# A change to a kernel

A Trainium2 kernel in Tile. Each change is traced through the code before it is run; then its result is given, and at the end why.

## The inputs

From the reference program:

~~~python
D_MODEL = 1024
BATCH = 1
SEQ = 1024
DEPTH = 1
DEC_BATCH = 8
DEC_SEQ = 1
PAST_LEN = 8192
PAGE_SIZE = 128
D_CONV = D_MODEL // 2
CONF_KERNEL = 31
N_HEADS = 8
HEAD_K = 128
HEAD_V = 128
QK_DIM = N_HEADS * HEAD_K
V_DIM = N_HEADS * HEAD_V
QKV_DIM = 2 * QK_DIM + V_DIM
SHORT_CONV = 4
CHUNK = 64
D_FF = 4 * D_MODEL
N_MOD = 6
EPS = 1e-6
IN_SIZES = (2 * D_CONV, QKV_DIM, V_DIM, N_HEADS, N_HEADS, D_MODEL, D_MODEL)
IN_OFFSETS = tuple(int(o) for o in np.cumsum(IN_SIZES)[:-1])
D_IN = int(sum(IN_SIZES))
kernel_name = 'hybrid_conformer_gdn_step'
_first_inputs = setup_inputs
_narrow_inputs = setup_inputs
~~~

The reference program's inputs, by name, type and shape:

~~~text
x_prompt: float32 [1, 1024, 1024]
x_sample: float32 [8, 1, 1024]
c_prompt: float32 [1, 1024]
c_sample: float32 [8, 1024]
state_conf_conv: float32 [1, 8, 30, 512]
state_qkv_conv: float32 [1, 8, 3, 3072]
state_delta: float32 [1, 8, 8, 128, 128]
w_ada: float32 [1, 1024, 6144]
b_ada: float32 [1, 6144]
norm1_w: float32 [1, 1024]
w_in: float32 [1, 1024, 7184]
conf_dw_w: float32 [1, 31, 512]
conf_dw_b: float32 [1, 512]
conf_ln_w: float32 [1, 512]
conf_ln_b: float32 [1, 512]
w_conf_out: float32 [1, 512, 1024]
gdn_conv_w: float32 [1, 4, 3072]
a_log: float32 [1, 8]
dt_bias: float32 [1, 8]
gdn_norm_w: float32 [1, 128]
w_gdn_out: float32 [1, 1024, 1024]
w_o: float32 [1, 1024, 1024]
norm2_w: float32 [1, 1024]
w_ff1: float32 [1, 1024, 4096]
w_ff2: float32 [1, 4096, 1024]
final_norm_w: float32 [1024]
~~~

## The kernel

This version passes the check below. Parts that the changes do not touch are left out, as marked.

~~~python
from contextlib import ExitStack
import heapq
import concourse.bass as bass
import concourse.tile as tile
from concourse import mybir
F32 = mybir.dt.float32
F32R = mybir.dt.float32r
AF = mybir.ActivationFunctionType
ALU = mybir.AluOpType
AX = mybir.AxisListType
PSUM = bass.MemoryType.PSUM
DRAM = bass.MemoryType.DRAM
D = 1024
S = 1024
B = 8
T = S + B
NG = T // 3
H = 8
C = 128
NC = S // C
DC = 512
KC = 31
DFF = 4096
EPS = 1e-6
SL = 1064
OFF = dict(u=0, ug=512, q=1024, k=2048, v=3072, z=4096, ba=5120, ga=5136, gb=6160)
def _tokens(side):
    out, grp = [], None
    for w in side.replace("(", " ( ").replace(")", " ) ").split():
        if w == "(":
            grp = []
        elif w == ")":
            out.append(grp)
            grp = None
        elif grp is not None:
            grp.append(w)
        else:
            out.append([w])
    return out
def _reshape(shape, pat, sizes):
    lhs, rhs = (_tokens(x) for x in pat.split("->"))
    dim = dict(sizes)
    for n, names in zip(shape, lhs):
        known, miss = 1, None
        for w in names:
            if w in dim:
                known *= dim[w]
# ... lines 48 to 58 left out
class Ref:
    def __init__(self, t, chain, box, shape):
        self.t, self.chain, self.box, self.shape = t, chain, box, shape
    def _ext(self, step, shape, box=None):
        return Ref(self.t, self.chain + (step,), box or self.box, shape)
    def __getitem__(self, idx):
        idx = idx if isinstance(idx, tuple) else (idx,)
        shape, box = [], []
        for i, n in enumerate(self.shape):
            x = idx[i] if i < len(idx) else slice(None)
            if isinstance(x, int):
                box.append((x, x + 1))
            else:
                a, b, _ = x.indices(n)
                shape.append(b - a)
                box.append((a, b))
        return self._ext(("[]", idx, {}), shape, None if self.chain else box)
    def rearrange(self, pat, **k):
        return self._ext(("rearrange", (pat,), k), _reshape(self.shape, pat, k))
    def bitcast(self, dt):
        return self._ext(("bitcast", (dt,), {}), self.shape)
    def unsqueeze(self, d):
        return self._ext(("unsqueeze", (d,), {}), self.shape[:d] + [1] + self.shape[d:])
    def to_broadcast(self, s):
        return self._ext(("to_broadcast", (s,), {}), list(s))
    def partition_broadcast(self, n):
        return self._ext(("partition_broadcast", (n,), {}), [n] + self.shape)
    def free(self):
        n = 1
        for x in self.shape[1:]:
            n *= x
        return n
    def real(self):
        ap = self.t.ap
        for name, a, k in self.chain:
            ap = ap[a] if name == "[]" else getattr(ap, name)(*a, **k)
        return ap
class Tile(Ref):
    def __init__(self, cls, shape, dtype, name):
        super().__init__(self, (), [(0, n) for n in shape], list(shape))
        self.cls, self.dtype, self.name = cls, dtype, name
        self.acc, self.left, self.ap, self.slot, self.end = [], 0, None, None, 0.0
class Op:
    __slots__ = ("alts", "prio", "idx", "tiles", "preds", "succs", "npred", "avail", "start", "eng", "fin", "table", "done")
ENG = ("PE", "ACT", "DVE", "POOL", "SP")
HOP = 0.2
TABLE = {AF.Exp: "exp", AF.Silu: "silu", AF.Tanh: "", AF.Sqrt: "sqrt"}
def _overlap(a, b):
    for (p, q), (r, s) in zip(a, b):
        if q <= r or s <= p:
            return False
    return True
class Plan:
    def __init__(self, tc, rings, caps):
        self.tc, self.nc = tc, tc.nc
        self.rings, self.caps = rings, caps
        self.ops, self.prio, self.grp = [], 0.0, None
        self.touch, self.after, self.last = (), (), None
        self.now = {e: 0.0 for e in ENG}
        self.slots = {r: {i: 0.0 for i in range(n)} for r, (_, n) in rings.items()}
        self.used = {}
        self.hw = {"PE": tc.nc.tensor, "ACT": tc.nc.scalar, "DVE": tc.nc.vector, "POOL": tc.nc.gpsimd, "SP": tc.nc.sync}
        self.dma = 0.0
        self.tab = None
        self.n = 0
        self.late = {}
    def tile(self, cls, shape, name, dtype=F32):
        return Tile(cls, shape, dtype, name)
    def cost(self, eng, m, args, kw, refs, out):
        if m == "dma_start":
            n = 4
            for x in next((r.shape for r in refs if r.t.cls != "dram"), [128, 768]):
                n *= x
            return n / 345e3
        if eng == "PE":
            if m == "transpose":
                return max(0.107, args[0].free() / 1200.0) if args[0].shape[0] > 32 else 0.03
            rhs, n = kw["rhs"], kw["rhs"].free()
            if rhs.t.dtype == F32R:
                return max(n / 2400.0 + 0.003, 0.06)
            k = kw["lhsT"].shape[0]
            return max(4 * n / 2400.0, 0.214) if k > 64 else (0.08 if k > 32 else 0.034)
        n = out.free()
        if m in ("tensor_reduce", "tensor_tensor_reduce"):
            n = max(r.free() for r in refs)
        if eng == "ACT":
            return 0.05 + n / 1130.0 + (0.13 if kw.get("accum_out") is not None else 0.0)
        if eng == "DVE":
            fast = m in ("tensor_scalar", "tensor_copy", "memset") and all(r.t.cls not in ("mm", "x", "s") for r in refs)
            if m == "reciprocal":
                return 0.1 + n * 5.0 / 960
            return 0.13 + n / (1920.0 if fast else 960.0)
        if m == "tensor_tensor" and ALU.pow in args:
            return 0.05 + 0.164 * n
        if m == "tensor_tensor":
            return 0.05 + n * 0.0022
        return 0.06 + n * 0.001 * (3.6 if m == "tensor_copy" and n < 512 else 1.0)
    def call(self, eng, m, args, kw):
        refs = [x for x in list(args) + list(kw.values()) if isinstance(x, Ref)]
        out = args[0] if args and isinstance(args[0], Ref) else kw.get("out")
        outs = [x for x in (out, kw.get("accum_out")) if isinstance(x, Ref)]
        return (m, args, kw), outs, refs, self.cost(eng, m, args, kw, refs, out), m
    def add(self, alts, reads, writes):
        op = Op()
        op.alts, op.prio, op.idx, op.done = alts, self.prio, self.n, False
        self.n += 1
        op.preds, op.succs, op.tiles, op.table = set(), [], [], None
# ... lines 166 to 171 left out
        for w, refs in ((False, reads), (True, writes)):
            for r in refs:
                for q, box, qw in r.t.acc:
                    if (w or qw) and q is not op and _overlap(box, r.box):
                        op.preds.add(q)
        for w, refs in ((False, reads), (True, writes)):
            for r in refs:
                if w:
                    r.t.acc = [x for x in r.t.acc if not all(c <= a and b <= d for (a, b), (c, d) in zip(x[1], r.box))]
                r.t.acc.append((op, r.box, w))
                if r.t not in seen:
# ... lines 183 to 190 left out
        self.touch = ()
        op.preds.update(self.after)
        self.after = ()
        self.last = op
        op.preds = [q for q in op.preds]
        self.ops.append(op)
        return op
    def rec(self, eng, m, args, kw):
        c, outs, refs, dur, _ = self.call(eng, m, args, kw)
        reads = [r for r in refs if not any(r is o for o in outs)]
        if self.grp is not None:
            g = self.grp
            g[0].append(c)
            g[1].extend(reads)
            g[2].extend(outs)
            g[3] += dur
            return None
        return self.add({eng: ([c], dur)}, reads, outs)
    def group(self, eng):
        plan = self
        class G:
            def __enter__(self):
                plan.grp = [[], [], [], 0.0]
            def __exit__(self, *a):
                g, plan.grp = plan.grp, None
                def uniq(refs):
                    res = {}
                    for r in refs:
                        res[(id(r.t), tuple(r.box))] = r
                    return list(res.values())
                plan.add({eng: (g[0], g[3])}, uniq(g[1]), uniq(g[2]))
        return G()
    def any(self, *calls):
        alts = {}
        for eng, m, args, kw in calls:
            c, outs, refs, dur, _ = self.call(eng, m, args, kw)
            alts[eng] = ([c], dur)
        return self.add(alts, [r for r in refs if not any(r is o for o in outs)], outs)
    def fits(self, op, t):
        need = {}
        for x in op.tiles:
            if x.slot is None and x.cls in self.caps:
                ring, cap = self.caps[x.cls]
                u = self.used.get(x.cls, 0) + need.get(x.cls, 0)
# ... lines 235 to 241 left out
        for r, k in byring.items():
            if sum(1 for f in self.slots[r].values() if f is not None and f <= t + 1e-9) < k:
                return False
        return True
    def place(self, op, t):
        for x in op.tiles:
            if x.slot is None:
                if x.cls in self.caps:
                    ring = self.caps[x.cls][0]
                    f, i = min((f, i) for i, f in self.slots[ring].items() if f is not None)
                    self.slots[ring][i] = None
                    x.slot = (ring, i)
                    self.used[x.cls] = self.used.get(x.cls, 0) + 1
                else:
                    x.slot = (x.cls, None)
    def run(self, name=""):
        ops, self.ops = self.ops, []
        for op in ops:
            op.preds = [q for q in op.preds]
            op.npred = sum(1 for q in op.preds if not q.done)
            for q in op.preds:
                if not q.done:
                    q.succs.append(op)
        cand = {e: [] for e in ENG}
        events = []
        seq = 0
        def ready(op):
            nonlocal seq
            op.avail = 0.0
            for q in op.preds:
                same = len(op.alts) == 1 and q.eng in op.alts and q.eng != "SP"
                op.avail = max(op.avail, q.fin + (0.0 if same else HOP))
            seq += 1
            heapq.heappush(events, (op.avail, seq, op))
        for op in ops:
            if op.npred == 0:
                ready(op)
        todo = len(ops)
        t = min(self.now.values())
        order = []
        while todo:
            while events and events[0][0] <= t + 1e-9:
                _, _, x = heapq.heappop(events)
                if isinstance(x, Op):
                    for e in x.alts:
                        cand[e].append(x)
            placed = False
            for e in ENG:
                if self.now[e] > t + 1e-9:
                    continue
                best, key = None, None
                dead = False
                for x in cand[e]:
                    if x.done:
                        dead = True
                        continue
                    k = x.prio
                    if e == "ACT" and x.table and self.tab and x.table != self.tab:
                        k += self.switch
                    k = (k, x.idx)
                    if (key is None or k < key) and self.fits(x, t):
                        if len(x.alts) > 1:
                            mine = t + x.alts[e][1]
                            if any(max(self.now[o], t) + x.alts[o][1] < mine - 1e-9 for o in x.alts if o != e):
                                continue
                        best, key = x, k
# ... lines 308 to 314 left out
                calls, dur = op.alts[e]
                op.eng, op.start, op.done = e, t, True
                if e == "ACT" and op.table and op.table != self.tab:
                    self.tab = op.table
                    dur += 1.28
                if calls[0][0] == "dma_start":
                    self.now[e] = t + (0.1 if e != "SP" else 0.5)
                    self.dma = max(self.dma, t + 0.6) + dur
                    op.fin = self.dma + 1.4
                else:
                    self.now[e] = op.fin = t + dur
                order.append(op)
                todo -= 1
                placed = True
                for x in op.tiles:
                    x.left -= 1
                    x.end = max(x.end, op.fin)
                    if x.left == 0 and x.slot[1] is not None:
                        self.slots[x.slot[0]][x.slot[1]] = x.end + HOP
                        seq += 1
                        heapq.heappush(events, (x.end + HOP, seq, x))
                        self.used[x.cls] -= 1
                for s in op.succs:
# ... lines 338 to 344 left out
            if not nxt:
                stuck = [(x.idx, x.prio, [(y.name, y.cls) for y in x.tiles if y.slot is None]) for e in ENG for x in cand[e]][:12]
                live = {}
                for x in ops:
                    if not x.done:
                        for y in x.tiles:
                            if y.slot is not None and y.left > 0 and y.cls in ("x", "mm", "s", "Tc", "w"):
                                live.setdefault((y.cls, y.name, id(y)), []).append(
                                    (x.idx, x.prio, list(x.alts), [c[0] for c in list(x.alts.values())[0][0]][:1], [(q.idx) for q in x.preds if not q.done], [(z.name, z.cls) for z in x.tiles if z.slot is None]))
                for k, v in live.items():
                    print(k, v[:2])
# ... lines 356 to 358 left out
        for op in sorted(order, key=lambda o: (o.start, o.idx)):
            for x in op.tiles:
                if x.ap is None:
                    ring, i = x.slot
                    pool = self.late.get((ring, i)) or (self.rings[ring][0] if i is not None else self.pools[ring])
                    x.ap = pool.tile(x.shape, x.dtype, name=x.name, tag=f"{ring}_{i}" if i is not None else f"{x.name}_{id(x)}", bufs=1)
# ... lines 365 to 369 left out
    def __init__(self, plan, name):
        self._p, self._n = plan, name
    def __getattr__(self, m):
        return lambda *a, **k: self._p.rec(self._n, m, a, k)
def hybrid(tc, I, O, stop=99):
    nc = tc.nc
    with ExitStack() as ctx:
        ctx.enter_context(tc.manual_schedule())
        def pool(name, space=None, st=ctx, **k):
            if space is not None:
                k["space"] = space
            return st.enter_context(tc.tile_pool(name=name, bufs=1, **k))
# ... lines 382 to 396 left out
        plan = Plan(tc, rings, caps)
        plan.pools = {"const": cst, "dram": dr}
        plan.switch = 60.0
        V, A, P, TE, SP = (Eng(plan, e) for e in ("DVE", "ACT", "POOL", "PE", "SP"))
        tl = plan.tile
        def const(shape, name, dt=F32):
            return tl("const", shape, name, dt)
        def bank(cls, name):
            return tl(cls, [128, 512], name)
        def copy(out, in_, engs=("ACT", "DVE")):
            plan.any(*[(e, "copy" if e == "ACT" else "tensor_copy", (out, in_), {}) for e in engs])
        def sub(out, a, b, engs=("POOL", "DVE")):
            plan.any(*[(e, "tensor_tensor", (out, a, b, ALU.subtract), {}) for e in engs])
        def f32(r):
            return r.bitcast(F32)
# ... lines 412 to 459 left out
        def ada_round(r):
            ps = bank("x", "ada")
            for k in range(8):
                for j in range(4):
                    wk = tl("raw", [128, 512], "wk")
                    SP.dma_start(wk, I["w_ada"][0, k * 128:(k + 1) * 128, r * 2048 + j * 512:r * 2048 + j * 512 + 512])
                    TE.matmul(ps[32 * j:32 * j + 32, :], lhsT=cT[:, k, :], rhs=wk, start=(k == 0), stop=(k == 7),
                              tile_position=(0, 32 * j))
            mo = tl("one", [128, 512], "mo")
            copy(mo, ps)
            ps2 = bank("x", "adaT")
            for c in range(4):
                TE.transpose(ps2[:, c * 128:(c + 1) * 128], mo[:, c * 128:(c + 1) * 128], ident)
            V.tensor_tensor(
                modT[:, 16 * r:16 * r + 16, :].rearrange("p (j c) b -> p j c b", c=4),
                ps2.rearrange("p (c j b) -> p j c b", c=4, j=4)[:, :, :, 0:9],
                bada[:, 16 * r:16 * r + 16].rearrange("p (j c) -> p j c", c=4).unsqueeze(3).to_broadcast([128, 4, 4, 9]),
                ALU.add)
# ... lines 478 to 518 left out
        plan.prio = 1
        for i in range(9):
            residual_T(i)
        plan.prio = 0
# ... lines 523 to 533 left out
        chain = [None]
        def wload(W, col, kt, dest=(), n=128, after=(), ahead=False):
            hi = tl("w", [128, kt, n], "whi", F32R)
            lo = tl("w", [128, kt, n], "wlo", F32R)
            step = 512 // n
            for k0 in range(0, kt, step):
                raw = tl("raw", [128, step, n], "raw")
                if k0 == 0:
                    plan.touch, plan.after = tuple(dest) + (() if ahead else (hi, lo)), tuple(after)
                else:
                    plan.after = (load,)
                SP.dma_start(raw, W[k0 * 128:(k0 + step) * 128, col:col + n].rearrange("(k p) n -> p k n", p=128))
                load = plan.last
                if k0 == 0:
                    plan.touch = (hi, lo)
                else:
                    plan.after = (split,)
                copy(hi[:, k0:k0 + step], raw, ("ACT",))
                split = plan.last
                sub(lo[:, k0:k0 + step], raw, f32(hi[:, k0:k0 + step]), ("POOL",))
            return hi, lo
        def mm(hi, lo, kt, xs, evac, M=128):
            for n in range(3):
                ps = bank("mm", "mm")
                first = None
                for k in range(kt):
                    xh, xl = xs(k)
                    with plan.group("PE"):
                        for i, (a, b) in enumerate(((hi, xh), (hi, xl), (lo, xh))):
                            TE.matmul(ps[0:M, 0:NG], lhsT=a[:, k, 0:M], rhs=b[:, n * NG:(n + 1) * NG],
                                      start=(k == 0 and i == 0), stop=(k == kt - 1 and i == 2))
                    first = first or plan.last
                    if n == 0 and k == 0:
                        chain[0] = plan.last
                plan.first = first
                evac(slice(n * NG, (n + 1) * NG), ps[0:M, 0:NG], n)
        def hx(k):
            return Hh[k], Hl[k]
# ... lines 572 to 577 left out
        V.tensor_tensor(bl, wba, f32(bh), ALU.subtract)
        bat = tl("gt", [128, T], "bat")
        mm(bh, bl, 8, hx, lambda ns, ps, n: V.tensor_copy(bat[0:16, ns], ps), M=16)
        pb = bank("x", "baT")
        for n in range(9):
# ... lines 583 to 593 left out
        V.tensor_scalar(beta, beta, 1.0, None, op0=ALU.add)
# ... lines 595 to 602 left out
        V.tensor_scalar(zz, ex, 2.0, None, op0=ALU.add)
# ... lines 604 to 609 left out
        V.scalar_tensor_tensor(ex, ex, 1.0, zz, op0=ALU.add, op1=ALU.mult)
        V.tensor_scalar(xa, xa, 0.0, None, op0=ALU.max)
        V.scalar_tensor_tensor(xa, ex, 2.0, xa, op0=ALU.mult, op1=ALU.add)
        eal = const([128, 8], "eal")
# ... lines 614 to 624 left out
        TE.transpose(pb[0:72, 0:128], gc.rearrange("p h n -> p (h n)"), ident)
        gTs = tl("one", [72, 128], "gTs")
        V.tensor_copy(gTs, pb[0:72, 0:128])
        scrG = tl("dram", [72, 128], "scrG")
        SP.dma_start(scrG, gTs)
        glb = tl("one", [128, 8, 9], "glb")
        SP.dma_start(glb, scrG[:, 127:128].rearrange("a o -> (a o)").partition_broadcast(128).rearrange("p (h n) -> p h n", n=9))
        egl = const([128, 8, 9], "egl")
        edec = const([128, 8, 9], "edec")
        A.activation(egl, glb, AF.Exp)
        V.tensor_tensor(edec, glb, gc, ALU.subtract)
        A.activation(edec, edec, AF.Exp)
        sab = const([8, 2, 8], "sab")
        A.activation(sab[:, 0, :], xa[0:8, :, 8], AF.Exp)
        V.tensor_copy(sab[:, 1, :], beta[0:8, :, 8])
        scrS = tl("dram", [8, 16], "scrS")
        SP.dma_start(scrS, sab.rearrange("b a h -> b (a h)"))
        abB = const([128, 8, 2, 8], "abB")
        SP.dma_start(abB, scrS.rearrange("b c -> (b c)").partition_broadcast(128).rearrange("p (b a h) -> p b a h", b=8, a=2))
        pk = const([128, 24, 11], "pk")
        spl = {c: [tl("dram", [128, T], f"sp_{c}{i}") for i in range(8)] for c in ("z", "ga", "gb")}
        aD = [tl("dram", [128, T], f"aD{i}") for i in range(4)]
        oTd = [tl("dram", [128, S], f"oTd{h}") for h in range(8)]
        Ub = [const([128, 4, 128], f"U{i}") for i in range(2)]
        for t in Ub:
            P.memset(t, 0.0)
        pk_last = [None]
        def qkv_tile(m, c, i):
            raw = tl("rawq", [128, SL], "rawq")
            hi, lo = wload(w_in, OFF[c] + 128 * i, 8, (raw,))
            P.memset(raw[:, 0:3], 0.0)
            mm(hi, lo, 8, hx, lambda ns, ps, n: copy(raw[:, 3 + ns.start:3 + ns.stop], ps, ("ACT",)))
            P.tensor_copy(pk[:, m, :], raw[:, S:S + 11])
            pk_last[0] = plan.last
            out = tl("qkv", [128, S], "qkv" + c)
            V.tensor_scalar(out, raw[:, 0:S], gcw[:, 0, m:m + 1], None, op0=ALU.mult)
            for j in range(1, 4):
                V.scalar_tensor_tensor(out, raw[:, j:j + S], gcw[:, j, m:m + 1], out, op0=ALU.mult, op1=ALU.add)
            A.activation(out, out, AF.Silu)
            return out
        NU = 4
        Sst = {}
        def tok_T(src, o, *dest):
            pb = bank("x", "tT")
            plan.touch = dest
            with plan.group("PE"):
                for j in range(4):
                    TE.transpose(pb[:, j * 128:(j + 1) * 128], src[:, o + j * 128:o + (j + 1) * 128], ident)
            return pb
        def u4(name):
            return tl(name, [128, 512], name)
        def r4(ap):
            return ap.rearrange("p (n c) -> p n c", c=128)
        def unit(h, hf, qT, kT, vT):
            o0 = hf * 512
            c0 = 4 * hf
            U = Ub[hf]
            Gb = u4("Gb")
# ... lines 683 to 710 left out
            for n2 in range(2):
                pbt = bank("x", "kq")
                plan.touch = (Am, att)
                pb = pbt.rearrange("p (n a c) -> p n a c", n=2, a=2)
                with plan.group("PE"):
                    for j in range(2):
                        cs = slice((2 * n2 + j) * 128, (2 * n2 + j + 1) * 128)
# ... lines 718 to 750 left out
            def flat(t):
                return t.rearrange("p u j -> p (u j)")
            Tt = tl("Tt", [128, NU, 32], "Tt")
            V.transpose(flat(Tt), flat(T32))
            W = NU * 32
# ... lines 756 to 799 left out
            W = NU * 64
# ... lines 801 to 805 left out
            pb = bank("s", "k64b")
            with plan.group("PE"):
                for n in range(NU):
                    TE.matmul(pb[64:128, n * 64:n * 64 + 64], lhsT=A4[0:64, n, 64:128], rhs=Ut[0:64, n * 64:n * 64 + 64],
                              start=True, stop=True, tile_position=(0, 64))
            copy(Ut[64:128], pb[64:128, 0:W])
            pb = bank("s", "k128")
            with plan.group("PE"):
                for n in range(NU):
                    TE.matmul(pb[0:64, n * 64:n * 64 + 64], lhsT=Ut[64:128, n * 64:n * 64 + 64], rhs=U[64:128, n, 64:128],
# ... lines 816 to 819 left out
            S_ = Sst.get(h)
            for n in range(4):
                cs = slice(n * 128, (n + 1) * 128)
                cn = c0 + n
                if S_ is None:
                    R = vtok[:, cs]
                else:
                    pw = bank("s", "pw")[:, 0:128]
                    TE.matmul(pw, lhsT=khT[:, cs], rhs=S_, start=True, stop=True)
                    R = tl("R", [128, 128], "R")
# ... lines 830 to 848 left out
                S_ = Sn
            Sst[h] = S_
            if hf == 1:
                SP.dma_start(O["new_delta_prompt"][0, 0, h], S_)
            sq = tl("s8", [128, 4], "sq")
# ... lines 854 to 863 left out
        def gate(c, i):
            func, scl = (AF.Silu, 1.0) if c == "z" else (AF.Tanh, 0.5)
            gt = tl("gt", [128, T], "gt")
            hi, lo = wload(w_in, OFF[c] + 128 * i, 8, (gt,))
            mm(hi, lo, 8, hx, lambda ns, ps, n: A.activation(gt[:, ns], ps, func, scale=scl))
            SP.dma_start(spl[c][i], gt)
        plan.prio = 60
        csr = tl("cs", [128, 2, 512], "csr")
        SP.dma_start(csr[0:120], I["state_conf_conv"][0].rearrange("(a b) t c -> (b t) a c", a=2))
        cstT = tl("cs", [128, 4, 8, 30], "cstT")
        for ip in range(2):
            pb = bank("x", "csT")
            for i in range(2):
                for a in range(2):
                    TE.transpose(pb[:, i * 240 + a * 120:i * 240 + a * 120 + 120],
                                 csr[0:120, a, (2 * ip + i) * 128:(2 * ip + i + 1) * 128], ident[0:120, 0:120])
            copy(cstT[:, 2 * ip:2 * ip + 2], pb[:, 0:480].rearrange("p (i b t) -> p i b t", i=2, b=8))
        for i in range(4):
            V.tensor_tensor(cstT[:, i], cstT[:, i], cdw[:, 0:30, i].unsqueeze(1).to_broadcast([128, 8, 30]), ALU.mult)
        csS = const([128, 4, 8], "csS")
        V.tensor_reduce(csS, cstT, axis=AX.X, op=ALU.add)
        V.tensor_scalar(cdw, cdw, 0.5, None, op0=ALU.mult)
        av_op = [None]
        def conformer(i):
            sg = tl("gt", [128, T], "sg")
            hi, lo = wload(w_in, OFF["ug"] + 128 * i, 8, (sg,))
            mm(hi, lo, 8, hx, lambda ns, ps, n: A.activation(sg[:, ns], ps, AF.Tanh, scale=0.5))
            gl = tl("glu", [128, SL], "glu")
            hi, lo = wload(w_in, OFF["u"] + 128 * i, 8, (gl,))
            P.memset(gl[:, 0:KC - 1], 0.0)
            mm(hi, lo, 8, hx, lambda ns, ps, n: V.scalar_tensor_tensor(
                gl[:, 30 + ns.start:30 + ns.stop], sg[:, ns], 1.0, ps, op0=ALU.add, op1=ALU.mult))
            pb = bank("x", "cfT")
            TE.transpose(pb[0:38, 0:128], gl[:, S:S + 38], ident)
            cfo = tl("cfo", [38, 128], "cfo")
            A.mul(cfo, pb[0:38, 0:128], 0.5)
            SP.dma_start(O["new_conf_prompt"][0, 0, :, i * 128:(i + 1) * 128], cfo[0:30])
            SP.dma_start(O["new_conf_sample"][0, :, 29, i * 128:(i + 1) * 128], cfo[30:38])
            plan.prio = 1800
            av = tl("av", [128, T], "av")
            V.tensor_scalar(av[:, 0:S], gl[:, 0:S], cdw[:, 0, i:i + 1], dwb[:, i:i + 1], op0=ALU.mult, op1=ALU.add)
            for j in range(1, KC):
                V.scalar_tensor_tensor(av[:, 0:S], gl[:, j:j + S], cdw[:, j, i:i + 1], av[:, 0:S],
                                       op0=ALU.mult, op1=ALU.add)
            cs1 = tl("s8", [128, 8], "cs1")
            V.scalar_tensor_tensor(cs1, gl[:, S + 30:T + 30], cdw[:, 30, i:i + 1], csS[:, i, :], op0=ALU.mult, op1=ALU.add)
            V.tensor_scalar(av[:, S:T], cs1, dwb[:, i:i + 1], None, op0=ALU.add)
            SP.dma_start(aD[i], av)
            av_op[0] = plan.last
        plan.prio = 3000
        SP.dma_start(O["new_conf_sample"][0, :, 0:29, :], I["state_conf_conv"][0, :, 1:30, :])
        SP.dma_start(O["new_qkv_sample"][0, :, 0:2, :], I["state_qkv_conv"][0, :, 1:3, :])
        for h in range(H):
            plan.prio = 100 * h + 10
            cur = [qkv_tile(b + h, c, h) for b, c in ((8, "k"), (0, "q"), (16, "v"))]
            plan.prio = 100 * h + 20
            for hf in range(2):
                unit(h, hf, cur[1], cur[0], cur[2])
            if h % 2 == 0:
                plan.prio = 100 * h + 115
                conformer(h // 2)
        plan.prio = 2000
        for i in range(8):
            gate("z", i)
        for i in range(8):
            gate("gb", i)
        for i in range(8):
            gate("ga", i)
        h_op, h_mm = chain[0], plan.first
        plan.prio = 1500
        plan.after = (pk_last[0],)
        qst = tl("cs", [128, 24, 8, 3], "qst")
        for g3 in range(3):
            qr = tl("s0", [128, 1024], "qr")
            plan.after = (pk_last[0],)
            SP.dma_start(qr[0:24], I["state_qkv_conv"][0, :, :, g3 * 1024:(g3 + 1) * 1024].rearrange("b j c -> (b j) c"))
            pb = bank("x", "qsT")
            for m in range(8):
                TE.transpose(pb[:, m * 24:m * 24 + 24], qr[0:24, m * 128:(m + 1) * 128], ident[0:24, 0:24])
            copy(qst[:, 8 * g3:8 * g3 + 8], pb[:, 0:192].rearrange("p (m b j) -> p m b j", m=8, b=8))
        for g3 in range(3):
            qo = tl("s0", [128, 1024], "qo")
            for hf in range(2):
                pb = bank("x", "qoT")
                with plan.group("PE"):
                    for m in range(4):
                        TE.transpose(pb[0:11, m * 128:(m + 1) * 128], pk[:, g3 * 8 + hf * 4 + m, :], ident)
                copy(qo[0:11, hf * 512:(hf + 1) * 512], pb[0:11])
            SP.dma_start(O["new_qkv_prompt"][0, 0, :, g3 * 1024:(g3 + 1) * 1024], qo[0:3])
            SP.dma_start(O["new_qkv_sample"][0, :, 2, g3 * 1024:(g3 + 1) * 1024], qo[3:11])
        sc = tl("one", [128, 24, 8], "sc")
# ... lines 955 to 969 left out
        V.tensor_scalar(kq[:, :, :, 1], sc[:, 0:8].rearrange("p h b -> p b h"), 128.0 ** -0.5, None, op0=ALU.mult)
        kq_op = plan.last
        kqp = tl("one", [128, 8, 8], "kqp")
        V.tensor_tensor(kqp, kq[:, :, :, 0], kq[:, :, :, 1], ALU.mult)
# ... lines 974 to 978 left out
        for b in range(8):
            s0 = tl("s0", [128, 8, 128], "s0")
            plan.after = (kq_op,)
            SP.dma_start(s0, I["state_delta"][0, b].rearrange("h k v -> k h v"))
            for h in range(8):
# ... lines 984 to 1000 left out
        V.reciprocal(dof, dof)
        V.tensor_tensor(oS, oS, dot, ALU.mult)
        oTs = const([128, 8, 8], "oTs")
        V.tensor_scalar(oTs, oS.rearrange("p b h -> p h b"), gnw, None, op0=ALU.mult)
        pb = bank("x", "vrT")
        TE.transpose(pb[0:64, 0:128], vnT.rearrange("p b h -> p (b h)"), ident)
        vrow = tl("one", [64, 128], "vrow")
        V.tensor_copy(vrow, pb[0:64, 0:128])
        scrV = tl("dram", [64, 128], "scrV")
        SP.dma_start(scrV, vrow)
        vr_op = plan.last
        for b in range(8):
            s0 = tl("s0", [128, 8, 128], "s0b")
            plan.after = (vr_op,)
            SP.dma_start(s0, I["state_delta"][0, b].rearrange("h k v -> k h v"))
            vb = tl("cs", [128, 8, 128], "vb")
            SP.dma_start(vb, scrV[8 * b:8 * b + 8, :].partition_broadcast(128))
            for h in range(8):
                A.activation(vb[:, h, :], vb[:, h, :], AF.Copy, scale=kq[:, b, h, 0:1])
                V.scalar_tensor_tensor(s0[:, h, :], s0[:, h, :], al[:, b, h:h + 1], vb[:, h, :], op0=ALU.mult, op1=ALU.add)
            SP.dma_start(O["new_delta_sample"][0, b].rearrange("h k v -> k h v"), s0)
        plan.prio = 1900
        rB = tl("gt", [128, T], "rB")
        avs = [tl("avl", [128, T], f"avl{i}") for i in range(4)]
        for i in range(4):
            plan.after = (av_op[0],)
            SP.dma_start(avs[i], aD[i])
        for n in range(3):
            ns = slice(n * NG, (n + 1) * NG)
            pmean = bank("x", "pmean")
            for i in range(4):
                TE.matmul(pmean[:, 0:NG], lhsT=onesD, rhs=avs[i][:, ns], start=(i == 0), stop=(i == 3))
            pvar = bank("s", "pvar")
            for i in range(4):
                V.tensor_tensor(avs[i][:, ns], avs[i][:, ns], pmean[:, 0:NG], ALU.subtract)
                sqv = tl("sq", [128, NG], "sqv")
                A.activation(sqv, avs[i][:, ns], AF.Square)
                TE.matmul(pvar[:, 0:NG], lhsT=onesD, rhs=sqv, start=(i == 0), stop=(i == 3))
            A.activation(rB[:, ns], pvar[:, 0:NG], AF.Sqrt, bias=epst)
            V.reciprocal(rB[:, ns], rB[:, ns])
        Ah = [tl("a", [128, T], f"a_hi{i}", F32R) for i in range(4)]
        Al = [tl("a", [128, T], f"a_lo{i}", F32R) for i in range(4)]
        for i in range(4):
            V.tensor_tensor(avs[i], avs[i], rB, ALU.mult)
            A.activation(avs[i], avs[i], AF.Silu, bias=lnb[:, i:i + 1], scale=lnw[:, i:i + 1])
            copy(Ah[i], avs[i])
            sub(Al[i], avs[i], f32(Ah[i]))
        plan.prio = 2100
        ada_round(1)
        ada_round(2)
        plan.prio = 2400
        tD = [tl("dram", [128, T], f"tD{m}") for m in range(8)]
        w_c = I["w_conf_out"][0]
        for m in range(8):
            sa = tl("gt", [128, T], "sa")
            hi, lo = wload(w_c, m * 128, 4, (sa,), after=(chain[0],) if m else (h_op,))
            SP.dma_start(sa, spl["ga"][m])
            mm(hi, lo, 4, lambda k: (Ah[k], Al[k]),
               lambda ns, ps, n: V.scalar_tensor_tensor(sa[:, ns], sa[:, ns], 1.0, ps, op0=ALU.add, op1=ALU.mult))
            SP.dma_start(tD[m], sa)
        plan.prio = 2500
        Oh = [tl("o", [128, T], f"o_hi{k}", F32R) for k in range(8)]
        Ol = [tl("o", [128, T], f"o_lo{k}", F32R) for k in range(8)]
        for h in range(8):
            for n in range(3):
                ns = slice(n * NG, (n + 1) * NG)
                e = NG if n < 2 else NG - 8
                of, zt = tl("tmp", [128, NG], "of"), tl("tmp", [128, NG], "zt")
                plan.touch, plan.after = (Oh[h], Ol[h], zt), (h_mm,)
                SP.dma_start(of[:, 0:e], oTd[h][:, n * NG:n * NG + e])
                plan.after = (plan.last,)
                SP.dma_start(zt, spl["z"][h][:, ns])
                if n == 2:
                    V.tensor_copy(of[:, e:NG], oTs[:, h, :])
                plan.any(*[(g, "tensor_tensor", (of, of, zt, ALU.mult), {}) for g in ("POOL", "DVE")])
                copy(Oh[h][:, ns], of)
                sub(Ol[h][:, ns], of, f32(Oh[h][:, ns]))
        plan.prio = 2600
        Gh = [tl("g", [128, T], f"g_hi{k}", F32R) for k in range(8)]
        Gl = [tl("g", [128, T], f"g_lo{k}", F32R) for k in range(8)]
        w_g = I["w_gdn_out"][0]
        for m in range(8):
            hi, lo = wload(w_g, m * 128, 8, after=(chain[0],))
            def ev(ns, ps, n):
                sb, tt = tl("tmp", [128, NG], "sb"), tl("tmp", [128, NG], "tt")
                plan.touch, plan.after = (tt,), (plan.first,)
                SP.dma_start(sb, spl["gb"][m][:, ns])
                plan.after = (plan.first,)
                SP.dma_start(tt, tD[m][:, ns])
                V.scalar_tensor_tensor(sb, sb, 1.0, ps, op0=ALU.add, op1=ALU.mult)
                V.tensor_tensor(tt, tt, sb, ALU.add)
                copy(Gh[m][:, ns], tt)
                sub(Gl[m][:, ns], tt, f32(Gh[m][:, ns]))
            mm(hi, lo, 8, lambda k: (Oh[k], Ol[k]), ev)
        plan.prio = 2700
        V.tensor_scalar(modT[:, 16:24, :], modT[:, 16:24, :], 0.5, None, op0=ALU.mult)
        x1 = [tl("x1", [128, T], f"x1_{m}") for m in range(8)]
        sqa = tl("gt", [128, T], "sqa")
        w_o = I["w_o"][0]
        def gated(dst, base, gate, ns, n, ps, m):
            e = NG if n < 2 else NG - 8
            V.scalar_tensor_tensor(dst[:, n * NG:n * NG + e], ps[:, 0:e], modT[:, gate + m, 0:1],
                                   base[:, 0:e], op0=ALU.mult, op1=ALU.add)
            if n == 2:
                gs = tl("s8b", [128, 8], "gs")
                V.tensor_tensor(gs, ps[:, e:NG], modT[:, gate + m, 1:9], ALU.mult)
                V.tensor_tensor(dst[:, S:T], gs, base[:, e:NG], ALU.add)
        rings["s8b"], caps["s8b"] = (cst, 4), ("s8b", 4)
        plan.slots["s8b"] = {i: 0.0 for i in range(4)}
        for m in range(8):
            hi, lo = wload(w_o, m * 128, 8, after=(chain[0],))
            def ev(ns, ps, n):
                xr = tl("tmp", [128, NG], "xr")
                plan.after = (plan.first,)
                SP.dma_start(xr, xTd[:, m, ns])
                gated(x1[m], xr, 16, ns, n, ps, m)
                if m == 0:
                    A.activation(sqa[:, ns], x1[m][:, ns], AF.Square)
                else:
                    sq = tl("sq", [128, NG], "sq")
                    A.activation(sq, x1[m][:, ns], AF.Square)
                    plan.any(*[(g, "tensor_tensor", (sqa[:, ns], sqa[:, ns], sq, ALU.add), {}) for g in ("POOL", "DVE")])
            mm(hi, lo, 8, lambda k: (Gh[k], Gl[k]), ev)
        s2 = const([128, 8, 9], "s2")
        V.scalar_tensor_tensor(s2, modT[:, 32:40, :], 1.0, n2w.unsqueeze(2).to_broadcast([128, 8, 9]),
                               op0=ALU.add, op1=ALU.mult)
        H2h = [tl("h2", [128, T], f"h2_hi{k}", F32R) for k in range(8)]
        H2l = [tl("h2", [128, T], f"h2_lo{k}", F32R) for k in range(8)]
        rB2 = tl("gt", [128, T], "rB2")
        for n in range(3):
            ns = slice(n * NG, (n + 1) * NG)
            pb = bank("x", "ss2")
            TE.matmul(pb[:, 0:NG], lhsT=ones, rhs=sqa[:, ns], start=True, stop=True)
            A.activation(rB2[:, ns], pb[:, 0:NG], AF.Sqrt, bias=epst, scale=1.0 / D)
            V.reciprocal(rB2[:, ns], rB2[:, ns])
            e = NG if n < 2 else NG - 8
            for k in range(8):
                uu = tl("tmp", [128, NG], "uu")
                plan.any(*[(g, "tensor_tensor", (uu, x1[k][:, ns], rB2[:, ns], ALU.mult), {}) for g in ("POOL", "DVE")])
                if n == 2:
                    V.tensor_tensor(uu[:, e:NG], uu[:, e:NG], s2[:, k, 1:9], ALU.mult)
                    V.tensor_tensor(uu[:, e:NG], uu[:, e:NG], modT[:, 24 + k, 1:9], ALU.add)
                V.tensor_scalar(uu[:, 0:e], uu[:, 0:e], s2[:, k, 0:1], modT[:, 24 + k, 0:1], op0=ALU.mult, op1=ALU.add)
                copy(H2h[k][:, ns], uu)
# ... lines 1145 to 1151 left out
        NX = 3
# ... lines 1153 to 1155 left out
        if stop <= 5:
            return
        plan.prio = 5000
        w_1, w_2 = I["w_ff1"][0], I["w_ff2"][0]
        NGR = DFF // 512
        for g in range(NGR):
            fh, fl = [], []
            for j in range(4):
                fh.append(tl("f", [128, T], "f_hi", F32R))
                fl.append(tl("f", [128, T], "f_lo", F32R))
                hi, lo = wload(w_1, g * 512 + j * 128, 8, (fh[-1], fl[-1]), after=(chain[0],) if g or j else (), ahead=True)
                def ev(ns, ps, n):
                    r_ = tl("tmp", [128, NG], "r_")
                    A.activation(r_, ps, AF.Relu)
                    A.activation(fh[j][:, ns], r_, AF.Square)
                    V.tensor_tensor(r_, r_, r_, ALU.mult)
                    sub(fl[j][:, ns], r_, f32(fh[j][:, ns]))
                mm(hi, lo, 8, lambda k: (H2h[k], H2l[k]), ev)
            for mp in range(4):
                hi, lo = wload(w_2[g * 512:g * 512 + 512, :], mp * 256, 4, (), 256, (chain[0],), ahead=True)
                for mj in range(2):
                    m = 2 * mp + mj
                    def ev(ns, ps, n):
                        gated(x1[m], x1[m][:, ns], 40, ns, n, ps, m)
                    mm(hi[:, :, mj * 128:mj * 128 + 128], lo[:, :, mj * 128:mj * 128 + 128], 4,
# ... lines 1181 to 1207 left out
_INS = ['x_prompt', 'x_sample', 'c_prompt', 'c_sample', 'state_conf_conv', 'state_qkv_conv', 'state_delta',
# ... lines 1209 to 1211 left out
_OUTS = [('y_prompt', (1, 1024, 1024)), ('y_sample', (8, 1, 1024)), ('new_conf_prompt', (1, 1, 30, 512)),
# ... lines 1213 to 1228 left out
def kernel(**inputs):
# ... lines 1230 to 1235 left out
    I = {n: nc.dram_tensor(n, a.shape, mybir.dt.from_np(a.dtype), kind="ExternalInput").ap() for n, a in arrays.items()}
    O = {n: nc.dram_tensor(n, s, F32, kind="ExternalOutput").ap() for n, s in _OUTS}
# ... lines 1238 to 1242 left out
~~~

## The check

Each version is built for the chip and then run in the instruction-level simulator with its race detector on. The run must end, and the outputs must be finite and agree with the reference within bounds. A version can fail by a data race, a semaphore race, a deadlock, NaN or inf, wrong values, a read of memory that it has not written, or a refusal by the build. The simulator fills memory that was never written with NaN and refuses most reads of bytes that still belong to an earlier tile. Tile gives a tile its slot at its first write; tiles of one tag take their slots in the order in which the code first writes them, while other ready work may be reordered; a deadlock over slots is found when the kernel is built.

## Change 1, to the kernel above

~~~diff
--- before.py
+++ after.py
@@ -23,6 +23,8 @@
 DFF = 4096
 EPS = 1e-6
 SL = 1064
+CONVP = 2100
+CONVH = (6, 1)
 OFF = dict(u=0, ug=512, q=1024, k=2048, v=3072, z=4096, ba=5120, ga=5136, gb=6160)
 def _tokens(side):
     out, grp = [], None
@@ -102,6 +104,7 @@
     __slots__ = ("alts", "prio", "idx", "tiles", "preds", "succs", "npred", "avail", "start", "eng", "fin", "table", "done")
 ENG = ("PE", "ACT", "DVE", "POOL", "SP")
 HOP = 0.2
+SAME = 0.06
 TABLE = {AF.Exp: "exp", AF.Silu: "silu", AF.Tanh: "", AF.Sqrt: "sqrt"}
 def _overlap(a, b):
     for (p, q), (r, s) in zip(a, b):
@@ -270,7 +273,7 @@
             op.avail = 0.0
             for q in op.preds:
                 same = len(op.alts) == 1 and q.eng in op.alts and q.eng != "SP"
-                op.avail = max(op.avail, q.fin + (0.0 if same else HOP))
+                op.avail = max(op.avail, q.fin + (SAME if same and q.eng != "PE" else 0.0 if same else HOP))
             seq += 1
             heapq.heappush(events, (op.avail, seq, op))
         for op in ops:
@@ -643,6 +646,7 @@
         SP.dma_start(abB, scrS.rearrange("b c -> (b c)").partition_broadcast(128).rearrange("p (b a h) -> p b a h", b=8, a=2))
         pk = const([128, 24, 11], "pk")
         spl = {c: [tl("dram", [128, T], f"sp_{c}{i}") for i in range(8)] for c in ("z", "ga", "gb")}
+        glD = [tl("dram", [128, SL], f"glD{i}") for i in range(4)]
         aD = [tl("dram", [128, T], f"aD{i}") for i in range(4)]
         oTd = [tl("dram", [128, S], f"oTd{h}") for h in range(8)]
         Ub = [const([128, 4, 128], f"U{i}") for i in range(2)]
@@ -884,6 +888,7 @@
         V.tensor_reduce(csS, cstT, axis=AX.X, op=ALU.add)
         V.tensor_scalar(cdw, cdw, 0.5, None, op0=ALU.mult)
         av_op = [None]
+        conv_after = ()
         def conformer(i):
             sg = tl("gt", [128, T], "sg")
             hi, lo = wload(w_in, OFF["ug"] + 128 * i, 8, (sg,))
@@ -899,7 +904,11 @@
             A.mul(cfo, pb[0:38, 0:128], 0.5)
             SP.dma_start(O["new_conf_prompt"][0, 0, :, i * 128:(i + 1) * 128], cfo[0:30])
             SP.dma_start(O["new_conf_sample"][0, :, 29, i * 128:(i + 1) * 128], cfo[30:38])
-            plan.prio = 1800
+            SP.dma_start(glD[i], gl)
+        def conf_conv(i):
+            gl = tl("glu", [128, SL], "gl")
+            plan.after = conv_after
+            SP.dma_start(gl, glD[i])
             av = tl("av", [128, T], "av")
             V.tensor_scalar(av[:, 0:S], gl[:, 0:S], cdw[:, 0, i:i + 1], dwb[:, i:i + 1], op0=ALU.mult, op1=ALU.add)
             for j in range(1, KC):
@@ -919,6 +928,8 @@
             plan.prio = 100 * h + 20
             for hf in range(2):
                 unit(h, hf, cur[1], cur[0], cur[2])
+                if (h, hf) == CONVH:
+                    conv_after = (plan.last,)
             if h % 2 == 0:
                 plan.prio = 100 * h + 115
                 conformer(h // 2)
@@ -930,6 +941,9 @@
         for i in range(8):
             gate("ga", i)
         h_op, h_mm = chain[0], plan.first
+        plan.prio = CONVP
+        for i in range(4):
+            conf_conv(i)
         plan.prio = 1500
         plan.after = (pk_last[0],)
         qst = tl("cs", [128, 24, 8, 3], "qst")
@@ -1019,7 +1033,7 @@
                 A.activation(vb[:, h, :], vb[:, h, :], AF.Copy, scale=kq[:, b, h, 0:1])
                 V.scalar_tensor_tensor(s0[:, h, :], s0[:, h, :], al[:, b, h:h + 1], vb[:, h, :], op0=ALU.mult, op1=ALU.add)
             SP.dma_start(O["new_delta_sample"][0, b].rearrange("h k v -> k h v"), s0)
-        plan.prio = 1900
+        plan.prio = 2300
         rB = tl("gt", [128, T], "rB")
         avs = [tl("avl", [128, T], f"avl{i}") for i in range(4)]
         for i in range(4):
@@ -1050,15 +1064,6 @@
         ada_round(2)
         plan.prio = 2400
         tD = [tl("dram", [128, T], f"tD{m}") for m in range(8)]
-        w_c = I["w_conf_out"][0]
-        for m in range(8):
-            sa = tl("gt", [128, T], "sa")
-            hi, lo = wload(w_c, m * 128, 4, (sa,), after=(chain[0],) if m else (h_op,))
-            SP.dma_start(sa, spl["ga"][m])
-            mm(hi, lo, 4, lambda k: (Ah[k], Al[k]),
-               lambda ns, ps, n: V.scalar_tensor_tensor(sa[:, ns], sa[:, ns], 1.0, ps, op0=ALU.add, op1=ALU.mult))
-            SP.dma_start(tD[m], sa)
-        plan.prio = 2500
         Oh = [tl("o", [128, T], f"o_hi{k}", F32R) for k in range(8)]
         Ol = [tl("o", [128, T], f"o_lo{k}", F32R) for k in range(8)]
         for h in range(8):
@@ -1075,23 +1080,34 @@
                 plan.any(*[(g, "tensor_tensor", (of, of, zt, ALU.mult), {}) for g in ("POOL", "DVE")])
                 copy(Oh[h][:, ns], of)
                 sub(Ol[h][:, ns], of, f32(Oh[h][:, ns]))
-        plan.prio = 2600
-        Gh = [tl("g", [128, T], f"g_hi{k}", F32R) for k in range(8)]
-        Gl = [tl("g", [128, T], f"g_lo{k}", F32R) for k in range(8)]
+        plan.prio = 2500
         w_g = I["w_gdn_out"][0]
         for m in range(8):
             hi, lo = wload(w_g, m * 128, 8, after=(chain[0],))
             def ev(ns, ps, n):
-                sb, tt = tl("tmp", [128, NG], "sb"), tl("tmp", [128, NG], "tt")
+                sb = tl("tmp", [128, NG], "sb")
+                plan.after = (plan.first,)
+                SP.dma_start(sb, spl["gb"][m][:, ns])
+                V.scalar_tensor_tensor(sb, sb, 1.0, ps, op0=ALU.add, op1=ALU.mult)
+                SP.dma_start(tD[m][:, ns], sb)
+            mm(hi, lo, 8, lambda k: (Oh[k], Ol[k]), ev)
+        plan.prio = 2600
+        w_c = I["w_conf_out"][0]
+        Gh = [tl("g", [128, T], f"g_hi{k}", F32R) for k in range(8)]
+        Gl = [tl("g", [128, T], f"g_lo{k}", F32R) for k in range(8)]
+        for m in range(8):
+            hi, lo = wload(w_c, m * 128, 4, after=(chain[0],))
+            def ev(ns, ps, n):
+                sa, tt = tl("tmp", [128, NG], "sa"), tl("tmp", [128, NG], "tt")
                 plan.touch, plan.after = (tt,), (plan.first,)
-                SP.dma_start(sb, spl["gb"][m][:, ns])
+                SP.dma_start(sa, spl["ga"][m][:, ns])
                 plan.after = (plan.first,)
                 SP.dma_start(tt, tD[m][:, ns])
-                V.scalar_tensor_tensor(sb, sb, 1.0, ps, op0=ALU.add, op1=ALU.mult)
-                V.tensor_tensor(tt, tt, sb, ALU.add)
+                V.scalar_tensor_tensor(sa, sa, 1.0, ps, op0=ALU.add, op1=ALU.mult)
+                V.tensor_tensor(tt, tt, sa, ALU.add)
                 copy(Gh[m][:, ns], tt)
                 sub(Gl[m][:, ns], tt, f32(Gh[m][:, ns]))
-            mm(hi, lo, 8, lambda k: (Oh[k], Ol[k]), ev)
+            mm(hi, lo, 4, lambda k: (Ah[k], Al[k]), ev)
         plan.prio = 2700
         V.tensor_scalar(modT[:, 16:24, :], modT[:, 16:24, :], 0.5, None, op0=ALU.mult)
         x1 = [tl("x1", [128, T], f"x1_{m}") for m in range(8)]
~~~

### Trace

1. The hunks, in order.
- `CONVP = 2100`, `CONVH = (6, 1)`: two constants, a priority and a (head, half) pair.
- `SAME = 0.06` and its use in `ready`: alters the modelled start time `op.avail`; no buffer.
- `glD`: four new DRAM tiles [128, SL] = [128, 1064].
- `conv_after = ()`: a new variable of `hybrid`.
- `conformer` now ends with `SP.dma_start(glD[i], gl)`, the whole tile. The convolution moves to `conf_conv`, which takes a new tile of class "glu" and loads it with `SP.dma_start(gl, glD[i])`. `plan.prio = 1800` goes.
- Head loop: `conv_after = (plan.last,)` at h = 6, hf = 1.
- Four `conf_conv(i)` calls after the gates; they write `av`, `cs1`, `aD[i]`, `av_op`.
- Priority of the layer-norm block: 1900 to 2300.
- The `w_conf_out` loop (tile `sa` of class "gt", writes `tD`) is removed from its old place.
- The `w_gdn_out` loop now writes `tD[m][:, ns]` from `sb`; a new `w_conf_out` loop reads `tD`, `spl["ga"]`, `Ah`, `Al` and writes `Gh`, `Gl`.

2. `SAME`. `op.avail` only decides the place of an op in the planner's event heap. `op.preds` is untouched and an op still becomes ready only at `op.npred == 0`. The emitted order changes and every dependency stays.

3. Who writes `gl` in `conformer`? The tile is `tl("glu", [128, SL], "glu")`, columns 0 to 1063. T = 1024 + 8 = 1032, NG = 1032 // 3 = 344.
- `P.memset(gl[:, 0:KC - 1], 0.0)`: columns 0 to 29.
- The evacuation writes `gl[:, 30 + ns.start:30 + ns.stop]`: n = 0 gives 30 to 373, n = 1 gives 374 to 717, n = 2 gives 718 to 1061.
- `wload(..., (gl,))` puts `gl` in `plan.touch` on a DMA whose destination is `raw`; it moves no byte into `gl`.

The written range is 0:1062. SL = 1064 is two more than T + 30 = 1062. Is the count wrong? The passing reads say no: `gl[:, S:S + 38]` ends at 1062, `gl[:, S + 30:T + 30]` is 1054:1062, and `gl[:, j:j + S]` at j = 30 ends at 1054. SL is a padded width, also used by `rawq`, which is written only up to 3 + 1032 = 1035. No printed line of the passing version reads columns 1062 and 1063.

4. The new spill. `SP.dma_start(glD[i], gl)` passes `gl` without a slice, so `real()` returns the whole `ap`: [128, 1064] fp32, 4256 bytes a partition. Does it read only written bytes? Bytes 0 to 4247 were written in step 3. Bytes 4248 to 4255 of each of the 128 partitions have no writer under this tile.
- i = 0 (h = 0): the slot is either fresh, so those 8 bytes were never written, or it held an earlier tile of the same ring. The `rings` and `caps` tables are left out, so which of the two is not shown.
- i = 1, 2, 3 (h = 2, 4, 6): the same two columns again lack a writer in each new tile.

In `add`, the DMA's read box (0,128) × (0,1064) overlaps the memset and the three evacuations, so it waits for those four writes. Ordering gives the last two columns no writer. On every schedule this DMA reads memory that the tile `glu` has not written.

5. How does that read show? If the bytes still belong to an earlier tile, the simulator refuses the read at the DMA. If they were never written, the DMA source holds NaN in columns 1062 and 1063, and that is still a read of unwritten memory. Would such NaN travel to an output? `conf_conv` reloads all 1064 columns into the new `gl`, then reads `gl[:, 0:S]`, `gl[:, j:j + S]` up to 1054 and `gl[:, S + 30:T + 30]` up to 1062. No arithmetic touches the two columns, so no output is spoiled. The fault lies in the DMA's read itself.

6. The reload. `glD[i]` is written over its full box by the spill, and `SP.dma_start(gl, glD[i])` is recorded later as a read of the same box, so `add` makes the spill a predecessor. `conv_after` is assigned in the body of `hybrid`, and `conf_conv` reads it at call time, after the head loop: it holds the last op of `unit(6, 1, ...)`. `plan.after` is consumed by the very next op, the load. `conformer(3)` is recorded at h = 6, so all four `glD` have a writer before `conf_conv(0)`.

7. `h_op, h_mm = chain[0], plan.first` is taken before the `conf_conv` calls, which call no `mm`. `av_op[0]` ends as the store of `aD[3]`; each `SP.dma_start(avs[i], aD[i])` also depends on the store of its own `aD[i]` through the overlap test. `cdw` is halved once, before any convolution op is recorded.

8. Slots of class "glu". Eight tiles now pass through the class in place of four. A `conformer` tile is released after the transpose and the spill, neither of which needs another "glu" tile. A `conf_conv` load needs its spill done, so it holds no slot while waiting for its own source. `conf_conv(0)` may take a slot before `conformer(3)` gets one; it then needs an "av" and an "s8" slot, and `av` is released by the store to `aD`. No cycle shows in the printed lines; the caps and part of `fits` are left out.

9. The swapped projections, values. Before: `tD` = (ga + 1)·conf, then G = `tD` + (gb + 1)·gdn. After: `tD` = (gb + 1)·gdn with kt = 8 over `Oh`, `Ol`, then G = `tD` + (ga + 1)·conf with kt = 4 over `Ah`, `Al`. The sum is the same. `tD[m]` is written at 0:344, 344:688, 688:1032 and read at the same three boxes, each read recorded after its write. Each `scalar_tensor_tensor` has one PSUM input, `ps`, on the vector engine; the Trainium skill, PSUM — Partial Sum Buffer, allows at most one such tensor input. The DMAs touch SBUF and DRAM only.

10. Waits lost with the removed block. `after=(h_op,)` for m = 0 is gone. The first `w_g` load now has `after=(chain[0],)`, and `chain[0]` there is the first matmul group of `gate("ga", 7)`, the same op as `h_op`, since `ada_round` does not call `mm`. The wait is preserved.

11. Lifetimes. `Ah`, `Al` now live until `Gh`, `Gl` are written, while `Oh`, `Ol` die before. If "a" and "g" share a ring, the planner could get stuck at build time. The ring table is left out, so this stays an open possibility and no total can be formed.

12. Weighing. The spill in step 4 reads columns 1062 and 1063 of `gl`, which no line writes; this holds on every schedule and first occurs at `conformer(0)`. A stuck plan or lack of space (steps 8, 11) would come earlier, at build, but rests on unseen lines and is only possible. Values and dependencies close in steps 6, 7, 9 and 10. A pass needs the simulator to let a DMA carry unwritten padding through silently. The forecast is a failure by a read of memory that the tile has not written, at `SP.dma_start(glD[i], gl)`.

Verdict before the run: it reads memory that it has not written, or goes out of bounds (chance of passing: 17 in 100).

### Result

The version read memory that it had not written, or went out of bounds.

~~~text
RuntimeError: Attempt to read data for sbuf tensor glu_99 (id: 18) accessed memory that's partially uninitialized
~~~

## Trying a fix

Step 4 found it. The message's `glu_99` is a tile of class "glu"; "partially uninitialized" fits its columns 1062 and 1063, read by the unsliced spill. The load in `conf_conv` copies the same full width, so both transfers must stop at T + 30 = 1062.

~~~diff
--- before.py
+++ after.py
@@ -905,9 +905,9 @@
             SP.dma_start(O["new_conf_prompt"][0, 0, :, i * 128:(i + 1) * 128], cfo[0:30])
             SP.dma_start(O["new_conf_sample"][0, :, 29, i * 128:(i + 1) * 128], cfo[30:38])
-            SP.dma_start(glD[i], gl)
+            SP.dma_start(glD[i][:, 0:T + 30], gl[:, 0:T + 30])
         def conf_conv(i):
             gl = tl("glu", [128, SL], "gl")
             plan.after = conv_after
-            SP.dma_start(gl, glD[i])
+            SP.dma_start(gl[:, 0:T + 30], glD[i][:, 0:T + 30])
             av = tl("av", [128, T], "av")
             V.tensor_scalar(av[:, 0:S], gl[:, 0:S], cdw[:, 0, i:i + 1], dwb[:, i:i + 1], op0=ALU.mult, op1=ALU.add)
~~~

The spill now reads exactly the columns that the memset and three evacuations write, and the reload covers every column the convolution reads, up to 1062. Boxes still overlap, so the spill stays before the reload. The failing version had been built, so slots sufficed; the slightly shorter modelled transfer could shift the plan. A later fault in the swapped projections may still have been hidden, but steps 9 and 10 hold, so a pass is likely. Chance of passing: 85 in 100.

The patched version passed the check.

The pass confirms that the spill's two unwritten columns were the refused read and, in the simulator, that the swapped projections and the moved convolution agree with the reference; the patched version was not run on a chip. The patch cures the fault: spill and reload stop at T + 30, no order is added and no part of the change is given up. The printed code shows no other whole-tile copy with such padding.

## Why change 1 failed

A copy counts as reading its whole source range, used or not; the run shows that the simulator refuses one whose source is partly unwritten. Before the change the padding was harmless because the printed reads of `gl` were slices ending at column 1061 or before. The unsliced access also stays inside the tile, so by the code a chip would only copy stale bytes that nothing consumes: only the checker objects (not run on a chip).

The trace in hindsight. Step 4 decided it, on the count of step 3. One clause of step 7 is too wide: the products of `cstT` with `cdw[:, 0:30, i]`, the taps over the sample state, are recorded before `cdw` is halved; of the convolution's ops, the halving precedes only those of `conf_conv`. This order is unchanged from the passing kernel and has no part in the failure. The result settles the doubt of step 12: the simulator did not let the padding pass silently. Steps 8 and 11 rested on the left-out `rings`, `caps` and part of `fits`; the failing version built and reached the simulator, and the patched version keeps the same tile classes, priorities and swapped projections and passed, so no stuck plan or lack of space arose. That pass also agrees with steps 6, 9 and 10 in the simulator.

To carry over. When a change adds a DMA or a compute instruction that reads a whole tile without a slice, compare the tile's declared shape with the union of the ranges its writers cover; a padded width such as SL can leave columns that no writer covers and that the unsliced access reads.
